# A change to a kernel

A Trainium2 kernel in raw Bass for eight cores. Each change is traced through the code before it is run; then its result is given, and at the end why.

## The inputs

From the reference program:

~~~python
D_MODEL = 1024
BATCH = 32
SEQ = 256
DEPTH = 2
DEC_BATCH = 2
DEC_SEQ = 2048
PAST_LEN = 512
GRID_W = 64
N_MIXERS = 2
N_HEADS = 16
HEAD_DIM = D_MODEL // N_HEADS
N_FOURIER_GROUPS = 4
FOURIER_GROUP = D_MODEL // N_FOURIER_GROUPS
WIN_ROWS_MAX = 8
WIN_COLS = 16
D_FF = -(-8 * D_MODEL // (3 * 256)) * 256
N_FOURIER_LAYERS = (DEPTH + N_MIXERS - 1) // N_MIXERS
N_NA_LAYERS = DEPTH // N_MIXERS
N_NORMS = 4
EPS = 1e-6
Q_BLOCK = 128
NEG_INF = -1e30
def setup_inputs(seed: int = 0) -> dict:
    key = jax.random.key(seed)
    ks = jax.random.split(key, 16)
    f32 = jnp.float32
    n = lambda k, shape, s: (jax.random.normal(k, shape, f32) * s)
    return {
        "x_prompt": n(ks[0], (BATCH, SEQ, D_MODEL), 1.0),
        "x_sample": n(ks[1], (DEC_BATCH, DEC_SEQ, D_MODEL), 1.0),
        "c": n(ks[2], (DEC_BATCH, D_MODEL), 1.0),
        "cache_k": n(ks[3], (DEC_BATCH, N_NA_LAYERS, PAST_LEN, N_HEADS, HEAD_DIM), 1.0),
        "cache_v": n(ks[4], (DEC_BATCH, N_NA_LAYERS, PAST_LEN, N_HEADS, HEAD_DIM), 1.0),
        "c_ctx": n(ks[5], (D_MODEL,), 1.0),
        "ada_w": n(ks[6], (DEPTH, D_MODEL, 6 * D_MODEL), 0.5 * D_MODEL ** -0.5),
        "ada_b": n(ks[7], (DEPTH, 6 * D_MODEL), 0.02),
        "norm_g": 1.0 + n(ks[8], (DEPTH, N_NORMS, D_MODEL), 0.01),
        "fourier_w_out": n(ks[9], (N_FOURIER_LAYERS, D_MODEL, D_MODEL), D_MODEL ** -0.5),
        "na_w_qkv": n(ks[10], (N_NA_LAYERS, D_MODEL, 3 * D_MODEL), D_MODEL ** -0.5),
        "na_rpb": n(ks[11], (N_NA_LAYERS, N_HEADS, 2 * WIN_ROWS_MAX - 1, 2 * WIN_COLS - 1), 0.1),
        "na_w_out": n(ks[12], (N_NA_LAYERS, D_MODEL, D_MODEL), D_MODEL ** -0.5),
        "ffn_w_gate": n(ks[13], (DEPTH, D_MODEL, D_FF), D_MODEL ** -0.5),
        "ffn_w_up": n(ks[14], (DEPTH, D_MODEL, D_FF), D_MODEL ** -0.5),
        "ffn_w_down": n(ks[15], (DEPTH, D_FF, D_MODEL), D_FF ** -0.5),
    }
~~~

## The kernel

This version passes the check below. Parts that the changes do not touch are left out, as marked.

~~~python
import numpy as np
import ml_dtypes
from contextlib import ExitStack
from itertools import chain
import concourse.bass as bass
import concourse.mybir as mybir
from concourse.bass_utils import run_bass_kernel_spmd
F32 = mybir.dt.float32
BF16 = mybir.dt.bfloat16
AF = mybir.ActivationFunctionType
ALU = mybir.AluOpType
D = 1024
DFF = 2816
NFC = 22
# ... lines 15 to 19 left out
class Sig:
# ... lines 21 to 27 left out
    def up(self, key, by=1):
        assert key not in self.seen, (self.name, key)
        self.seen.add(key)
        self.n += by
        self.at[key] = self.n
        return self.sem, by
    def of(self, key):
        if self.counting:
            return self.sem, self.at.get(key, 1)
        return self.sem, self.at[key]
class Ring:
# ... lines 39 to 42 left out
    def begin(self, tiles):
        self.tiles = tiles
        self.taken = 0
    def take(self, name):
        self.idx[name] = self.taken
        self.taken += 1
        return self.tile(name)
    def number(self, name):
        return self.idx.get(name, 0) % self.n
    def tile(self, name):
        return self.tiles[self.number(name)]
    def ended(self, name, sig, key):
        self.end[self.idx.get(name, 0)] = (sig, key)
    def before(self, name):
        i = self.idx.get(name, 0) - self.n
        if i < 0 or i not in self.end:
# ... lines 59 to 65 stand in the diff
    def din(name, shape, dt=F32):
        return nc.dram_tensor(name, list(shape), dt, kind="ExternalInput").ap()
    def dout(name, shape):
        return nc.dram_tensor(name, list(shape), F32, kind="ExternalOutput").ap()
    xT_in = {"p": din("xT_p", (128, 8192)), "so": din("xTo_s", (128, 4096)), "sh": din("xTh_s", (128, 2304))}
    xtok_in = din("xtok_s", (128, 16384))
    cT_in = din("cT", (128, 16))
    adaW = din("adaW", (48, 128, 2048))
    adaB_in = din("adaB", (128, 96))
    gT_in = din("gT", (128, 64))
    fwW = din("fwW", (4, 128, 2048))
    qkW = din("qkW", (8, 128, 2048))
    vW = din("vW", (4, 128, 2048))
    owW = din("owW", (4, 128, 2048))
    guW = din("guW", (44, 128, 2048))
    dW = din("dW", (16, 128, 2816))
# ... lines 82 to 92 left out
    def sb(name, off, shape, dt=BF16):
        t = nc.alloc_sbuf_tensor_at(name, [128] + list(shape), dt, offset=BASE + off)
        return t[(slice(None),) * (1 + len(shape))]
    with ExitStack() as st_:
        banks = [st_.enter_context(nc.psum_tensor("ps%d" % i, [128, 512], F32))[:, :] for i in range(8)]
        sig = {}
        for name in list(SIGS) + ["w8_%d" % i for i in range(4)] + ["wd_%d" % i for i in range(2)] + ["wx_%d" % i for i in range(4)] + \
                ["wdx_%d" % i for i in range(4)] + \
                ["stage_%d" % i for i in range(16)] + ["l_xp%d" % i for i in range(8)] + ["l_d%d" % i for i in range(4)] + ["bm_%d" % i for i in range(4)] + \
                ["ck_%d" % i for i in range(2)] + ["cv_%d" % i for i in range(2)] + ["so_%d" % i for i in range(5)]:
            s = T.setdefault(name, Sig(name))
            s.counting = counting
            s.begin(st_.enter_context(nc.semaphore("s_" + name)))
            sig[name] = s
        def ring(name, tiles):
            r = T.setdefault(("ring", name), Ring(len(tiles)))
            r.begin(tiles)
            return r
        MM, SQ, HT, QT, KT, SG, MSB = (sig[n] for n in ("mm", "sq", "hT", "qT", "kT", "sg", "msb"))
        LNV, RSTD, EVA, EVD, PROD, TN, XUP = (sig[n] for n in ("lnv", "rstd", "evA", "evD", "prod", "tn", "xup"))
# ... lines 113 to 119 stand in the diff
        L_XP = [sig["l_xp%d" % i] for i in range(8)]
        L_D = [sig["l_d%d" % i] for i in range(4)]
        ones = sb("ones", 0, (128,))
        dft256 = sb("dft256", 256, (3, 2, 256))
        bmc = sb("bmc", 256, (512,))
        cT = sb("cT", 3328, (8, 2), F32)
        scT = sb("scT", 3392, (8, 2))
        adaB = sb("adaB", 3424, (2, 48), F32)
        gT = sb("gT", 3808, (8, 8), F32)
        scal = sb("scal", 4064, (8,), F32)
        modT = sb("modT", 4096, (4, 48), F32)
        dv = sb("dv", 4864, (4, 32), F32)
        bbf = sb("bbf", 5376, (2, 8))
        fdc = sb("fdc", 5408, (2, 8), F32)
        xss = sb("xss", 5472, (24,), F32)
        xln = sb("xln", 5568, (24,), F32)
        xrs = sb("xrs", 5664, (24,), F32)
        xsc = sb("xsc", 5760, (4, 4), F32)
        ident = sb("ident", 5824, (128,))
        O_XP, O_XSO, O_XSH, O_W8, O_WD, O_RS = 6144, 38912, 55296, 64512, 80896, 92160
        O_TN, O_SG, O_SQ, O_A, O_B, O_SA, O_SB, O_ACT = 96256, 102400, 106496, 108544, 124928, 141312, 157696, 166912
        eps_v = scal[:, 2:3]
        Xp = sb("Xp", O_XP, (8, 1024), F32)
        Xso = sb("Xso", O_XSO, (8, 512), F32)
        Xsh = sb("Xsh", O_XSH, (8, 288), F32)
        msb_t = {("p", 0): sb("msb_p0", O_A, (8, 512), F32), ("p", 1): sb("msb_p1", O_B, (8, 512), F32),
# ... lines 146 to 151 stand in the diff
        wd = ring("wd", [sb("wd_%d" % i, O_WD + 5632 * i, (NFC, 128)) for i in range(2)])
        wx = ring("wx", [sb("wx%d" % i, O_SB + 4096 * i, (2, 8, 128)) for i in range(2)] +
                  [sb("wx%d" % (2 + i), O_XSH + 4096 * i, (2, 8, 128)) for i in range(2)])
        wdx = ring("wdx", [sb("wdx%d" % i, O_ACT + 22528 + 5632 * i, (NFC, 128)) for i in range(4)])
        rst = ring("rst", [sb("rst%d" % i, O_RS + 2048 * i, (512,), F32) for i in range(2)])
        tn = ring("tn", [sb("tn%d" % i, O_TN + 2048 * i, (512,), F32) for i in range(3)])
        sg = ring("sg", [sb("sg%d" % i, O_SG + 2048 * i, (512,), F32) for i in range(2)])
        sq = ring("sq", [sb("sq%d" % i, O_SQ + 1024 * i, (512,)) for i in range(2)])
        psum = ring("psum", banks[0:4])
        sc = ring("sc", banks[4:6])
        ot = ring("ot", banks[6:7])
        st = ring("st", banks[7:8])
        AB_p = sb("AB_p", O_ACT, (4, 8, 512))
        AB_s = sb("AB_s", O_SA, (16, 800))
        fT_p = [sb("fT_p0", O_ACT + 32768, (8, 512)), sb("fT_p1", O_WD, (8, 512))]
# ... lines 167 to 176 left out
        dftx = sb("dftx", O_SG, (4, 400))
# ... lines 178 to 181 left out
        stg = ring("stg", [sb("stg%d" % i, (O_ACT + 36864 + 2048 * i) if i < 4 else O_SG + 2048, (512,), F32) for i in range(5)])
        rec_p = ring("rec_p", [sb("rec_p%d" % i, O_SG + 1024 * i, (256,), F32) for i in range(2)])
# ... lines 184 to 201 left out
        def outs_of(stg_):
            return (0,) if stg_ in ("s.a", "s.1") else (0, 1)
        def before(stage_):
            return stage_[0] + "." + PREV[stage_[2]]
# ... lines 206 to 209 left out
        def width(g, blk):
            return WID[g][blk]
        def cols(g, blk):
            return slice(OFF[blk], OFF[blk] + WID[g][blk])
        def dvv(l, cd, kind):
            return dv[:, l * 2 + cd, kind * 8:(kind + 1) * 8]
        def mod(l, cd, a, b):
            return modT[:, l * 2 + cd, a:b]
        def gate_vec(stage_):
            l = LAYER[stage_[2]]
            return dvv(l, COND[stage_[0]], 1 if stage_[2] in "fa" else 3)
        def pre_vecs(stage_):
            l, cd = LAYER[stage_[2]], COND[stage_[0]]
            if stage_[2] in "fa":
                return dvv(l, cd, 0), mod(l, cd, 0, 8)
            return dvv(l, cd, 2), mod(l, cd, 24, 32)
        def pre_ring(nxt, blk):
            if nxt == "s.1":
                return sc
# ... lines 229 to 234 stand in the diff
            return [(l, part, j) for j in MODJ]
        def u_tile(P, kind, q):
            i = (P * 2 + kind) * 4 + q
            return U_lo[:, i] if i < 12 else U_hi[:, i - 12]
        def norm_steps(nxt, two):
            return 31 if two else 22
        def local_parts(u):
            if u == 4:
                return ((0, 0, 0, 0, 256), (0, 384, 256, 256, 512))
            if u == 5:
                return ((0, 128, 0, 0, 384), (1, 0, 384, -1, -1))
            return ((0, 256, 0, 128, 512), (1, 128, 384, 384, 512))
        def halo_cols(ap):
            return ap.rearrange("p (r c) -> p r c", c=32)[:, :, 24:32]
        def corner_cols(ap):
# ... lines 250 to 298 left out
        def pe_program(pe):
            def open_in(r, name):
                b = r.take(name)
                ev = r.before(name)
                if ev:
                    pe.wait_ge(*ev)
                return b
            def mods(units):
                for n0 in units:
                    n = ("mod",) + n0
                    wt = w8.take(n)
                    b = open_in(sc, n)
                    if n0 == (0, 0, MODJ[0]):
                        pe.wait_ge(*SCT.of("scT"))
                    pe.wait_ge(*landed(w8, "w8", n))
                    for a in range(2):
                        for dc in range(8):
                            m = pe.matmul(b[:, 2 * a:2 * a + 2], lhsT=wt[:, a, dc], rhs=scT[:, dc],
                                          start=dc == 0, stop=dc == 7)
                    m.then_inc(*MM.up(n))
                    w8.ended(n, MM, n)
                    yield
# ... lines 321 to 329 stand in the diff
                x = (stg_, "pre", blk)
                w = width(stg_[0], blk)
                r = pre_ring(stg_, blk)
                b = open_in(r, x) if c == 0 else r.tile(x)
                pe.wait_ge(*SQ.of(x + (c,)))
                m = pe.matmul(b[:, 0:w], lhsT=ones, rhs=hT_t[stg_[0], blk][:, c], start=c == 0, stop=c == 7)
                if c == 7:
                    m.then_inc(*MM.up(("st",) + x))
            def norm(nxt):
                prev = before(nxt)
                bl = outs_of(prev)
                post_stat(prev, 7, bl[-1])
                yield
                last = nxt[2] == "e"
                for k in range(1, (31 if len(bl) == 2 else 22)):
                    if not last:
# ... lines 346 to 350 left out
            def ffn_up(stg_, step):
                g = stg_[0]
                blks = outs_of(stg_)
                fresh = set(blks)
                def group(fc, wt, half, blk):
                    n = ("gu"[half], stg_, fc, blk)
                    b = open_in(psum, n)
                    w = width(g, blk)
# ... lines 359 to 369 left out
                for fc in range(sk):
                    held[fc] = w8.take(("gu", stg_, fc))
# ... lines 372 to 378 left out
                for fc in range(sk, NFC):
                    wt = up_ring(stg_, fc)[0].take(("gu", stg_, fc))
# ... lines 381 to 384 left out
            def ffn_down(stg_, step):
                g = stg_[0]
                blks = outs_of(stg_)
                prior = None
                for dc in range(8):
                    nd = ("dw", stg_, dc)
                    r, pre = down_ring(stg_, dc)
                    wt = r.take(nd)
                    for blk in blks:
                        n = ("m", stg_, dc, blk)
                        b = open_in(psum, n)
                        w = width(g, blk)
                        pe.wait_ge(*landed(r, pre, nd))
                        for fc in range(NFC):
                            if dc == 0 and (fc == 0 or fc > 17):
                                pe.wait_ge(*PROD.of((stg_, max(fc, 17), blk)))
                            m = pe.matmul(b[:, 0:w], lhsT=wt[:, fc], rhs=act_t[stg_][:, fc, cols(g, blk)],
                                          start=fc == 0, stop=fc == NFC - 1)
# ... lines 403 to 408 left out
            def project(stg_, src, waits, step):
                prior = None
                for jp in range(4):
                    n8 = ("pw", stg_, jp)
                    wt = w8.take(n8)
                    for a in range(2):
                        oc = 2 * jp + a
                        for blk in outs_of(stg_):
                            n = ("m", stg_, oc, blk)
                            b = open_in(psum, n)
                            w = width(stg_[0], blk)
# ... lines 420 to 437 left out
            def shifted(cd):
                n = ("fdc", cd)
                b = open_in(psum, n)
# ... lines 441 to 447 left out
            def over_channels(q, step):
                for tc in range(8):
                    n = ("cd", q, tc)
                    b = open_in(psum, n)
                    blk, o = tc // 4, (tc % 4) * 128
                    for cc in range(2):
                        if tc % 4 == 0:
                            pe.wait_ge(*HP.of((2 * q + cc, blk)))
# ... lines 456 to 459 left out
            def over_tokens(q, step):
                pe.wait_ge(*EVA.of(("cd", q, 6)))
                pe.wait_ge(*EVD.of(("cd", q, 7)))
                for lh in range(2):
                    for blk in range(2):
                        n = ("dft", "p", 2 * q + lh, blk)
                        b = open_in(psum, n)
# ... lines 467 to 474 left out
            def dft_s(step):
                pe.wait_ge(*L_DX.of("dftx"))
                for P in range(2):
                    for t in range(2):
# ... lines 479 to 483 left out
                        for dc in range(8):
                            n = ("dft", "s", P, t, dc)
                            b = open_in(psum, n)
# ... lines 487 to 492 left out
            def channel(step):
# ... lines 494 to 497 left out
                for blk in range(2):
                    w = width("s", blk)
                    for oc in range(8):
                        q, lh = oc // 2, oc % 2
                        n = ("ch", blk, oc)
                        b = open_in(psum, n)
# ... lines 504 to 516 left out
            def heads(stg_, jp, fresh, step):
                g = stg_[0]
                n8 = ("qk", stg_, jp)
                wt = w8.take(n8)
                for a in range(2):
                    oc = 2 * jp + a
                    for blk in ((0, 1) if oc >= 8 else outs_of(stg_)):
                        n = ("qk", stg_, oc, blk)
                        b = open_in(psum, n)
                        w = width(g, blk)
# ... lines 527 to 535 left out
            def values(stg_, vb, step):
                g = stg_[0]
                n8 = ("vw", stg_, vb)
                wt = w8.take(n8).rearrange("p a b c -> p (a b c)").rearrange("p (d n) -> p d n", d=8)
                for tc in range(8 if g == "p" else 7):
                    n = ("v", stg_, vb, tc)
                    b = open_in(psum, n)
                    blk, o = tc // 4, (tc % 4) * 128
                    rows = min(128, width(g, blk) - o)
# ... lines 545 to 551 left out
            def attend_p():
                def scores(x):
# ... lines 554 to 557 left out
                    b0 = open_in(sc, x + (0,))
                    b1 = open_in(sc, x + (1,))
# ... lines 560 to 566 left out
                def weigh(x):
# ... lines 568 to 574 left out
                    else:
                        pe.wait_ge(*OO.of(UNITS_P[i - 1 if i < 7 else i - 2]))
# ... lines 577 to 586 left out
                    for kc in range(2):
                        for h in range(2):
                            po = h * 64
                            m = pe.matmul(b[po:po + 64, 256:512], lhsT=ones[:, 0:64],
# ... lines 591 to 607 left out
            def attend_s():
# ... lines 609 to 612 left out
                for h in range(2):
                    po = h * 64
                    b = open_in(sc, ("cor", h))
# ... lines 616 to 622 left out
                def scores(hp, u):
                    x = ("s", hp, u)
                    b = [open_in(sc, x + (0,)), open_in(sc, x + (1,))]
# ... lines 626 to 645 left out
                def weigh(hp, u):
                    x = ("s", hp, u)
                    pT = pt_s.tile(x)
                    if u == 0:
                        o = open_in(ot, ("s", hp))
                        d = open_in(st, ("s", hp))
# ... lines 652 to 659 left out
                    if u < 4:
# ... lines 661 to 664 left out
                        for h in range(2):
                            po = h * 64
                            m = pe.matmul(d[po:po + 64], lhsT=ones[:, 0:64], rhs=pT[:, h], start=u == 0, stop=False,
                                          skip_group_check=True)
                    else:
                        for kt, ko, c0, q0, q1 in local_parts(u):
# ... lines 671 to 677 left out
                            for h in range(2):
                                po = h * 64
                                dd = halo_cols(d[po:po + 64]) if q0 < 0 else d[po:po + 64, q0:q1]
                                m = pe.matmul(dd, lhsT=ones[:, 0:64], rhs=pT[:, h, c0:c0 + n], start=False, stop=False,
                                              skip_group_check=True)
                    if u == 6:
# ... lines 684 to 688 left out
                        for h in range(2):
                            po = h * 64
                            m = pe.matmul(corner_cols(d[po:po + 64]), lhsT=ones[0:32, 0:64], rhs=pt_c[0:32, h, hp], start=False,
# ... lines 692 to 710 left out
            pe.wait_ge(*CST.of("ones"))
# ... lines 712 to 764 left out
            def out_p(blk):
                yield OO.of(("p", 3, 7))
# ... lines 767 to 776 left out
            def out_s(blk):
                yield OO.of(("s", 7, 1))
# ... lines 779 to 790 left out
        def act_program(act):
            def rstd_of(x):
                n = ("st",) + x
                w = width(x[0][0], x[2])
                t = rst.take(x)[:, 0:w]
                ev = rst.before(x)
                if ev:
                    act.wait_ge(*ev)
                if x[1] == "post":
                    r = post_ring(x[2])
# ... lines 801 to 804 left out
                act.activation(out=t, in_=r.tile(x)[:, 0:w], func=AF.Ln, bias=eps_v, scale=1.0 / D).then_inc(*LNV.up(x))
# ... lines 806 to 808 left out
            def norm(nxt):
                prev = before(nxt)
                g = nxt[0]
                bl = outs_of(prev)
                two = len(bl) == 2
                last = nxt[2] == "e"
                for blk in bl:
                    rstd_of((prev, "post", blk))
                yield
                if last:
# ... lines 819 to 822 left out
                def square(blk, c):
                    x = (nxt, "pre", blk)
                    act.wait_ge(*XUP.of((prev, blk, c)))
                    act.activation(out=hT_t[g, blk][:, c], in_=X(g, c, blk), func=AF.Square).then_inc(*SQ.up(x + (c,)))
                def shift(blk, c):
                    x = (nxt, "pre", blk, c)
                    if blk == 0 and c == 0:
                        act.wait_ge(*BIAS.of(("mod", LAYER[nxt[2]], 0 if nxt[2] == "a" else 1, MODJ[7], 1)))
                    act.wait_ge(*TN.of(x))
                    act.activation(out=hT_t[g, blk][:, c], in_=tn.tile(x)[:, 0:width(g, blk)], func=AF.Identity,
                                   bias=bvec[:, c:c + 1]).then_inc(*HT.up((nxt, blk, c)))
                    tn.ended(x, HT, (nxt, blk, c))
                for k in range(1, (31 if two else 22)):
                    if 0 <= k - 2 < 8:
                        square(0, k - 2)
                    if two and 0 <= k - 10 < 8:
                        square(1, k - 10)
                    if k == 12:
                        rstd_of((nxt, "pre", 0))
                    if k == 21 and two:
                        rstd_of((nxt, "pre", 1))
                    if 0 <= k - 14 < 8:
                        shift(0, k - 14)
# ... lines 846 to 859 stand in the diff
                act.activation(out=t, in_=psum.tile(n)[:, 0:w], func=AF.Square).then_inc(*SQ.up(x))
                act.activation(out=msb_t[stg_[0], blk][:, oc], in_=psum.tile(n)[:, 0:w], func=AF.Copy).then_inc(
                    *MSB.up((stg_, oc, blk)))
                psum.ended(n, MSB, (stg_, oc, blk))
            def ffn_up(stg_, step):
                g = stg_[0]
                blks = outs_of(stg_)
                def group(fc, half, blk):
                    if half == 0:
# ... lines 869 to 874 stand in the diff
                        act.wait_ge(*MM.of(n))
                        if stg_ == "p.1":
                            act.activation(out=t, in_=psum.tile(n)[:, 0:w], func=AF.Tanh, scale=0.5).then_inc(*SG.up(n))
                        else:
                            act.activation(out=t, in_=psum.tile(n)[:, 0:w], func=AF.Silu).then_inc(*SG.up(n))
                            psum.ended(n, SG, n)
                    step()
                sk = 4 if len(blks) == 2 else 0
                for blk in (0, 1):
                    for fc in range(sk):
                        for half in range(2):
                            group(fc, half, blk)
                for fc in range(sk, NFC):
                    for half in range(2):
                        for blk in blks:
                            group(fc, half, blk)
            def ffn_down(stg_, step):
                for dc in range(8):
                    for blk in outs_of(stg_):
                        evac_m(stg_, dc, blk)
                        step()
            def project(stg_, step):
                for oc in range(8):
                    for blk in outs_of(stg_):
                        evac_m(stg_, oc, blk)
                        step()
            def first_norm():
                for c in range(8):
                    act.wait_ge(*L_XP[c].of(c))
                    for blk in range(2):
                        act.activation(out=hT_t["p", blk][:, c], in_=X("p", c, blk), func=AF.Square).then_inc(
                            *SQ.up(("p.f", "pre", blk, c)))
                for blk in range(2):
                    rstd_of(("p.f", "pre", blk))
            def prep_s():
                for q in range(4):
                    i = 4 * q
                    junk = (u_tile(0, 0, q), u_tile(0, 1, q), u_tile(1, 0, q), spare)
                    for k in range(4):
                        act.wait_ge(*sig["stage_%d" % (4 * q + k)].of((q, k)))
# ... lines 915 to 919 left out
                    act.activation(out=xln[:, i:i + 4], in_=xss[:, i:i + 4], func=AF.Ln, bias=eps_v, scale=1.0 / D).then_inc(
# ... lines 921 to 956 left out
            def channel(step):
                for blk in range(2):
                    for oc in range(8):
                        n = ("ch", blk, oc)
                        if oc % 2 == 0:
                            act.wait_ge(*MM.of(n))
                            act.activation(out=fT_s[:, oc, cols("s", blk)], in_=psum.tile(n)[:, 0:width("s", blk)],
# ... lines 964 to 967 left out
            def heads(stg_, jp, step):
                g = stg_[0]
                for a in range(2):
                    oc = 2 * jp + a
                    for blk in ((0, 1) if oc >= 8 else outs_of(stg_)):
                        n = ("qk", stg_, oc, blk)
                        w = width(g, blk)
# ... lines 975 to 985 left out
            def values(stg_, vb, step):
                g = stg_[0]
                for tc in range(8 if g == "p" else 7):
# ... lines 989 to 991 left out
                        act.activation(out=V_p[:, tc, 256 * vb:256 * vb + 256], in_=psum.tile(n)[:, 0:256],
                                       func=AF.Copy).then_inc(*EVA.up(n))
                    if g == "s" and tc < 5:
                        if vb == 0 and tc == 0:
                            for t2 in (3, 4, 5, 6, 7):
                                nv = ("v", "p.a", 3, t2)
                                act.wait_ge(*sig["so_%d" % stg.number(nv)].of(nv))
                        act.wait_ge(*MM.of(n))
                        act.activation(out=V_s[:, tc, 256 * vb:256 * vb + 256], in_=psum.tile(n)[:, 0:256],
                                       func=AF.Copy).then_inc(*EVA.up(n))
                        psum.ended(n, EVA, n)
                    step()
            def attend_p():
                def recip(x):
                    t = rec_p.take(x)
# ... lines 1007 to 1012 stand in the diff
                    act.activation(out=t, in_=t, func=AF.Exp, scale=-1.0).then_inc(*REC.up(x))
                prior = None
                for vb in range(4):
                    for seq in range(4):
                        for hp in (2 * vb, 2 * vb + 1):
                            x = ("p", seq, hp)
                            t = pt_p.take(x)
                            ev = pt_p.before(x)
                            if ev:
                                act.wait_ge(*ev)
                            act.wait_ge(*MM.of(("sc",) + x))
                            for h in range(2):
                                act.activation(out=t[:, h], in_=sc.tile(x + (h,)), func=AF.Exp).then_inc(*PT.up(x + (h,)))
                                sc.ended(x + (h,), PT, x + (h,))
                            yield
# ... lines 1028 to 1034 left out
            def attend_s():
# ... lines 1036 to 1042 left out
                for hp in range(8):
                    for u in range(7):
                        x = ("s", hp, u)
                        t = pt_s.take(x)
                        ev = pt_s.before(x)
# ... lines 1048 to 1121 left out
            act.activation(out=xln[:, 0:1], in_=xss[:, 0:1], func=AF.Ln, bias=eps_v, scale=1.0 / D).then_inc(*XLN.up("table"))
# ... lines 1123 to 1125 left out
        def dve_program(dve):
            def mods(units):
                for n0 in units:
# ... lines 1129 to 1137 left out
                    for cd in range(2):
                        dve.tensor_tensor(out=mod(l, cd, o, o + 2), in0=bv[:, :, cd], in1=adaB[:, l, o:o + 2],
                                          op=ALU.add).then_inc(*BIAS.up(n + (cd,)))
                    sc.ended(n, BIAS, n + (1,))
                    if j == MODJ[3]:
                        dve.wait_ge(*BIAS.of(n + (1,)))
                        o = part * 24
                        for cd in range(2):
                            dve.scalar_tensor_tensor(out=dvv(l, cd, 2 * part), in0=mod(l, cd, o + 8, o + 16), scalar=1.0,
                                                     in1=gT[:, l * 4 + 2 * part], op0=ALU.add,
# ... lines 1148 to 1155 left out
            def norm(nxt):
                prev = before(nxt)
                g = nxt[0]
                bl = outs_of(prev)
                two = len(bl) == 2
                last = nxt[2] == "e"
# ... lines 1162 to 1166 left out
                def tail(blk, c):
                    x = (prev, "post", blk)
                    w = width(g, blk)
# ... lines 1170 to 1173 left out
                    t = tn.take(n)[:, 0:w]
                    ev = tn.before(n)
# ... lines 1176 to 1181 left out
                    dve.scalar_tensor_tensor(out=X(g, c, blk), in0=t, scalar=gtg[:, c:c + 1], in1=X(g, c, blk),
                                             op0=ALU.mult, op1=ALU.add).then_inc(*XUP.up((prev, blk, c)))
                    tn.ended(n, XUP, (prev, blk, c))
                def scale(blk, c):
                    x = (nxt, "pre", blk)
                    w = width(g, blk)
# ... lines 1188 to 1190 left out
                    t = tn.take(n)[:, 0:w]
                    ev = tn.before(n)
# ... lines 1193 to 1198 left out
                for k in range(1, (31 if two else 22)):
# ... lines 1200 to 1203 left out
                    if not last:
# ... lines 1205 to 1212 left out
            def ffn_up(stg_, step):
                g = stg_[0]
                blks = outs_of(stg_)
                def group(fc, half, blk):
                    if half == 1:
                        n = ("u", stg_, fc, blk)
                        ng = ("g", stg_, fc, blk)
                        w = width(g, blk)
                        t = sg.tile(ng)[:, 0:w]
                        a = act_t[stg_][:, fc, cols(g, blk)]
                        dve.wait_ge(*SG.of(ng))
                        if stg_ == "p.1":
                            if fc == 15 and blk == 0:
                                dve.wait_ge(*MM.of(("pv", "s", 7, 6)))
                            dve.scalar_tensor_tensor(out=t, in0=t, scalar=1.0, in1=psum.tile(ng)[:, 0:w], op0=ALU.add,
# ... lines 1228 to 1231 left out
                            dve.scalar_tensor_tensor(out=a, in0=t, scalar=0.5, in1=psum.tile(n)[:, 0:w], op0=ALU.mult,
                                                     op1=ALU.mult).then_inc(*PROD.up((stg_, fc, blk)))
                        else:
                            dve.wait_ge(*MM.of(n))
                            dve.tensor_tensor(out=a, in0=t, in1=psum.tile(n)[:, 0:w], op=ALU.mult).then_inc(
                                *PROD.up((stg_, fc, blk)))
                        psum.ended(n, PROD, (stg_, fc, blk))
                        sg.ended(ng, PROD, (stg_, fc, blk))
                    step()
                sk = 4 if len(blks) == 2 else 0
                for blk in (0, 1):
                    for fc in range(sk):
                        for half in range(2):
                            group(fc, half, blk)
                for fc in range(sk, NFC):
# ... lines 1247 to 1255 stand in the diff
                    next(m00, None)
                avec = pre_vecs("p.f")[0]
                dve.wait_ge(*DVEC.of((0, 0, "a", 0)))
                for c in range(8):
                    for blk in range(2):
                        x = ("p.f", "pre", blk)
                        if c == 0:
                            dve.wait_ge(*RSTD.of(x))
                        dve.scalar_tensor_tensor(out=hT_t["p", blk][:, c], in0=X("p", c, blk), scalar=avec[:, c:c + 1],
                                                 in1=rst.tile(x), op0=ALU.mult, op1=ALU.mult).then_inc(*HP.up((c, blk)))
                        if c == 7:
                            rst.ended(x, HP, (c, blk))
            def shift_tables():
                dve.wait_ge(*BIAS.of(("mod", 0, 0, MODJ[7], 1)))
                for cd in range(2):
# ... lines 1271 to 1278 left out
            def prep_s():
                for q in range(4):
# ... lines 1281 to 1288 left out
                    for k, src, term, plus in ((1, c, a, fold), (3, d, b, c)):
# ... lines 1290 to 1295 left out
                        dve.scalar_tensor_tensor(out=plus, in0=src, scalar=xsc[:, q, col:col + 1], in1=term,
                                                 op0=ALU.mult, op1=ALU.add).then_inc(*XUV.up((q, k, 0)))
                        dve.scalar_tensor_tensor(out=term, in0=src, scalar=xsc[:, q, 2 + col:3 + col], in1=term,
                                                 op0=ALU.mult, op1=ALU.add).then_inc(*XUV.up((q, k, 1)))
                        yield
                    dve.wait_ge(*XUV.of((q, 3, 1)))
                    for P in range(2):
# ... lines 1303 to 1305 left out
                        for kind in range(2):
                            s = 3 + (P + kind) % 2
                            dve.scalar_tensor_tensor(out=u_tile(P, kind, q), in0=v, scalar=scal[:, s:s + 1], in1=u,
                                                     op0=ALU.mult, op1=ALU.add).then_inc(*XU.up((q, P, kind)))
# ... lines 1310 to 1318 left out
            def over_tokens(q, step):
                for lh in range(2):
                    for blk in range(2):
# ... lines 1322 to 1327 left out
                        dve.tensor_scalar(out=fT_p[blk][:, oc, 0:512:256], in0=psum.tile(n)[:, 0:512:256], scalar1=fdc[:, 0, oc:oc + 1],
                                          scalar2=None, op0=ALU.add).then_inc(*DCF.up(("p", oc, blk)))
# ... lines 1330 to 1342 left out
            def channel(step):
                shifted(1, scal[:, 0:1])
                for blk in range(2):
                    w = width("s", blk)
                    for oc in range(8):
                        n = ("ch", blk, oc)
                        if oc % 2:
                            dve.wait_ge(*MM.of(n))
                            dve.tensor_copy(out=fT_s[:, oc, cols("s", blk)], in_=psum.tile(n)[:, 0:w]).then_inc(*EVD.up(n))
                            if blk == 1:
                                psum.ended(n, EVD, n)
                        if blk == 0:
                            dve.wait_ge(*(EVD if oc % 2 else EVA).of(n))
                            dve.tensor_scalar(out=fT_s[:, oc, 0:1], in0=psum.tile(n)[:, 0:1], scalar1=fdc[:, 1, oc:oc + 1],
                                              scalar2=None, op0=ALU.add).then_inc(*DCF.up(("s", oc)))
                            psum.ended(n, DCF, ("s", oc))
                        step()
# ... lines 1360 to 1365 stand in the diff
                for a in range(2):
                    oc = 2 * jp + a
                    for blk in ((0, 1) if oc >= 8 else outs_of(stg_)):
                        n = ("qk", stg_, oc, blk)
                        if oc >= 8 and g == "p":
                            t = stg.take(n)
                            ev = stg.before(n)
                            if ev:
                                dve.wait_ge(*ev)
                            dve.wait_ge(*KT.of((stg_, oc - 8, blk)))
                            dve.tensor_copy(out=t, in_=psum.tile(n)).then_inc(*STG.up(n))
                            psum.ended(n, STG, n)
                        elif oc >= 8:
                            dve.wait_ge(*MM.of(n))
                            dve.tensor_copy(out=kT_s[blk][:, oc - 8], in_=psum.tile(n)[:, 0:width(g, blk)]).then_inc(
# ... lines 1381 to 1383 left out
            def values(stg_, vb, step):
                g = stg_[0]
                for tc in range(8 if g == "p" else 7):
                    n = ("v", stg_, vb, tc)
                    if g == "p":
# ... lines 1389 to 1391 left out
                        t = stg.take(n)
                        ev = stg.before(n)
# ... lines 1394 to 1399 left out
                    elif tc >= 5:
                        if vb == 0 and tc == 5:
                            for t2 in (3, 4, 5, 6, 7):
                                nv = ("v", "p.a", 3, t2)
                                dve.wait_ge(*sig["so_%d" % stg.number(nv)].of(nv))
# ... lines 1405 to 1410 left out
            def attend_p():
                def finish(x):
                    _, seq, hp = x
                    dve.wait_ge(*REC.of(x))
                    dve.tensor_tensor(out=qT_p[:, hp, seq * 256:(seq + 1) * 256], in0=bank_p(x)[:, 0:256], in1=rec_p.tile(x),
                                      op=ALU.mult).then_inc(*OO.up(x))
                    rec_p.ended(x, OO, x)
# ... lines 1418 to 1429 left out
            def attend_s():
                yield
                def recip(hp, half):
                    n = ("s", hp, half)
                    if half == 0:
                        rec_s.take(("s", hp))
# ... lines 1436 to 1438 left out
                def finish(hp):
                    for half in range(2):
# ... lines 1441 to 1443 left out
                        dve.tensor_tensor(out=qT_s[:, hp, h], in0=ot.tile(("s", hp))[:, h], in1=rec_s.tile(("s", hp))[:, h],
                                          op=ALU.mult).then_inc(*OO.up(n))
                    ot.ended(("s", hp), OO, ("s", hp, 1))
                    st.ended(("s", hp), OO, ("s", hp, 1))
                for hp in range(8):
                    for u in range(7):
# ... lines 1450 to 1453 left out
                        if u >= 4:
                            x = ("s", hp, u)
                            for h in range(2):
# ... lines 1457 to 1461 left out
                                dve.tensor_tensor(out=b, in0=b, in1=bm.tile((hp, h))[:, u - 4], op=ALU.add).then_inc(
# ... lines 1463 to 1553 left out
        def pool_program(pool):
            def load8(name, src):
                ev = w8.before(name)
                if ev:
                    pool.wait_ge(*ev)
                pool.dma_start(out=w8.tile(name), in_=src.rearrange("p (a b c) -> p a b c", a=2, b=8)).then_inc(
                    *sig["w8_%d" % w8.number(name)].up(name, 16))
# ... lines 1561 to 1564 left out
            def ffn_up(stg_, step):
                l = LAYER[stg_[2]]
                blks = outs_of(stg_)
                sk = 4 if len(blks) == 2 else 0
                for fc in range(sk):
                    load8(("gu", stg_, fc), guW[l * NFC + fc])
                for _ in range(4 * sk):
                    step()
                for fc in range(sk, NFC):
                    load8(("gu", stg_, fc), guW[l * NFC + fc])
                    for _ in range(2 * len(blks)):
                        step()
            def load_down(stg_, dc):
                name = ("dw", stg_, dc)
                r, pre = down_ring(stg_, dc)
                ev = r.before(name)
                if ev:
                    pool.wait_ge(*ev)
                pool.dma_start(out=r.tile(name), in_=dW[LAYER[stg_[2]] * 8 + dc].rearrange("p (a b) -> p a b", a=NFC)).then_inc(
                    *sig["%s_%d" % (pre, r.number(name))].up(name, 16))
            def ffn_down(stg_, step):
                for dc in range(8):
                    load_down(stg_, dc)
                    for blk in outs_of(stg_):
                        step()
            def last_up(lo, hi):
                for fc in range(lo, hi):
# ... lines 1592 to 1595 left out
                    ev = r.before(name)
                    if ev:
                        pool.wait_ge(*ev)
                    pool.dma_start(out=r.tile(name), in_=guW[NFC + fc].rearrange("p (a b c) -> p a b c", a=2, b=8)).then_inc(
                        *sig["%s_%d" % (pre, r.number(name))].up(name, 16))
                    yield
            def attend_s():
                def pair(hp):
                    ck.take(hp)
                    ev = ck.before(hp)
                    if ev:
                        pool.wait_ge(*ev)
                    pool.dma_start(out=ck.tile(hp), in_=ckT_in[hp]).then_inc(*sig["ck_%d" % ck.number(hp)].up(hp, 16))
                    cv.take(hp)
                    ev = cv.before(hp)
                    if ev:
                        pool.wait_ge(*ev)
                    pool.dma_start(out=cv.tile(hp), in_=cv_in[hp].rearrange("p (a b) -> p a b", a=4)).then_inc(
                        *sig["cv_%d" % cv.number(hp)].up(hp, 16))
                    for h in range(2):
                        n = (hp, h)
                        bm.take(n)
                        ev = bm.before(n)
                        if ev:
                            pool.wait_ge(*ev)
                        pool.dma_start(out=bm.tile(n), in_=BM_in[2 * hp + h].rearrange("p (a b) -> p a b", a=3)).then_inc(
                            *sig["bm_%d" % bm.number(n)].up(n, 16))
# ... lines 1623 to 1637 left out
            pool.memset(ones, 1.0).then_inc(*CST.up("ones"))
# ... lines 1639 to 1710 left out
        def sp_program(sp):
# ... lines 1712 to 1718 left out
            for q in range(4):
                if q == 2:
                    sp.wait_ge(*HP.of((7, 1)))
# ... lines 1722 to 1727 left out
                for k in range(4):
                    sp.dma_start(out=stage[4 * q + k], in_=xtok_in[:, (4 * q + k) * 1024:(4 * q + k + 1) * 1024]).then_inc(
                        *sig["stage_%d" % (4 * q + k)].up((q, k), 16))
# ... lines 1731 to 1735 left out
            for vb in range(4):
                for oc in (8 + 2 * vb, 9 + 2 * vb):
                    for blk in range(2):
# ... lines 1739 to 1741 left out
                        sp.dma_start(out=kT_out[:, hp * 1024 + blk * 512:hp * 1024 + (blk + 1) * 512], in_=stg.tile(n)).then_inc(
                            *sig["so_%d" % stg.number(n)].up(n, 16))
                        stg.ended(n, sig["so_%d" % stg.number(n)], n)
                for tc in range(8):
                    n = ("v", "p.a", vb, tc)
                    sp.wait_ge(*STG.of(n))
                    sp.dma_start(out=v_out[:, tc * 1024 + vb * 256:tc * 1024 + (vb + 1) * 256], in_=stg.tile(n)[:, 0:256]).then_inc(
                        *sig["so_%d" % stg.number(n)].up(n, 16))
                    stg.ended(n, sig["so_%d" % stg.number(n)], n)
# ... lines 1751 to 1759 left out
            for tc in (3, 4, 5, 6, 7):
                n = ("v", "p.a", 3, tc)
                sp.wait_ge(*sig["so_%d" % stg.number(n)].of(n))
# ... lines 1763 to 1861 left out
def kernel(x_prompt, x_sample, c, cache_k, cache_v, c_ctx, ada_w, ada_b, norm_g,
# ... lines 1863 to 1881 left out
    for l in range(2):
        g = ffn_w_gate[l].reshape(8, 128, NFC, 128)
        u = ffn_w_up[l].reshape(8, 128, NFC, 128)
        gu.append(np.stack([g, u], axis=0).transpose(3, 2, 0, 1, 4).reshape(NFC, 128, 2048))
    shared["guW"] = np.ascontiguousarray(np.concatenate(gu, axis=0))
    dws = []
    for l in range(2):
        w = ffn_w_down[l].reshape(NFC, 128, 8, 128)
        dws.append(w.transpose(2, 1, 0, 3).reshape(8, 128, NFC * 128))
# ... lines 1891 to 1931 left out
~~~

## The check

Each version is built for the chip and then run in the instruction-level simulator with its race detector on. The run must end, and the outputs must be finite and agree with the reference within bounds. A version can fail by a data race, a semaphore race, a deadlock, NaN or inf, wrong values, a read of memory that it has not written, or a refusal by the build. The simulator fills memory that was never written with NaN and refuses most reads of bytes that still belong to an earlier tile. The race detector takes semaphore waits and drains, with what follows from them, as order. Queue order serves between TensorE's matmuls and transposes, except in the row-tile case below; on another engine it does not order a compute instruction's write after an earlier compute instruction's read, whatever the distance. It also counts as data races, when nothing orders them, two engines on one PSUM bank and 32-partition quadrant, reads included; two matmuls from different row tiles of one tiling mode into one bank and quadrant; and two Pool instructions in which different Q7 cores both read or both write the same 16 partitions, the cores being counted from each operand's start partition. A wait on an engine's compute instruction covers its earlier compute instructions. Most reads of SBUF or PSUM bytes last written under another tensor's name are refused, padding included.

## Change 1, to the kernel above

~~~diff
--- before.py
+++ after.py
@@ -59,7 +59,7 @@
             return None
         sig, key = self.end[i]
         return sig.of(key)
-SIGS = ("mm", "sq", "hT", "qT", "kT", "sg", "sgd", "kTs", "hp", "bsum", "msb", "lnv", "rstd", "evA", "evD", "prod", "tn", "xup", "bias", "dvec",
+SIGS = ("mm", "sq", "acc", "hT", "qT", "kT", "sg", "sgd", "kTs", "hp", "bsum", "msb", "lnv", "rstd", "evA", "evD", "prod", "tn", "xup", "bias", "dvec",
         "ca", "bbf", "fdc", "dcfix", "pT", "lnr", "rec", "oO", "stg", "xn", "xsq", "xln", "xrs", "xab", "xuv", "xu", "xsc",
         "cst", "sct", "l_c", "l_g", "l_b", "l_s", "l_f", "l_xo", "l_xh", "l_dx", "l_bmc", "out")
 def emit(nc, T, counting):
@@ -113,7 +113,7 @@
         BIAS, DVEC, CAS, BBF, FDC, DCF = (sig[n] for n in ("bias", "dvec", "ca", "bbf", "fdc", "dcfix"))
         PT, LNR, REC, OO, STG = (sig[n] for n in ("pT", "lnr", "rec", "oO", "stg"))
         XN, XSQ, XLN, XRS, XAB, XUV, XU, XSC = (sig[n] for n in ("xn", "xsq", "xln", "xrs", "xab", "xuv", "xu", "xsc"))
-        HP = sig["hp"]
+        HP, ACC = sig["hp"], sig["acc"]
         CST, SCT, SGD, KTS, BSUM = sig["cst"], sig["sct"], sig["sgd"], sig["kTs"], sig["bsum"]
         L_C, L_G, L_B, L_S, L_F, L_XO, L_XH, L_DX, L_BMC, OUT = (
             sig[n] for n in ("l_c", "l_g", "l_b", "l_s", "l_f", "l_xo", "l_xh", "l_dx", "l_bmc", "out"))
@@ -146,6 +146,7 @@
                  ("s", 0): sb("msb_s0", O_SA, (8, 512), F32), ("s", 1): sb("msb_s1", O_SB, (8, 288), F32)}
         hT_t = {("p", 0): sb("hT_p0", O_A, (8, 512)), ("p", 1): sb("hT_p1", O_B, (8, 512)),
                 ("s", 0): sb("hT_s0", O_SA, (8, 512)), ("s", 1): sb("hT_s1", O_SB, (8, 288))}
+        acc = [sb("acc%d" % i, O_SG + 2048 * i, (512,), F32) for i in range(2)]
         act_t = {"p.0": sb("act_p0", O_ACT, (NFC, 1024)), "s.0": sb("act_s0", O_ACT, (NFC, 800)),
                  "p.1": sb("act_p1", O_ACT, (NFC, 1024)), "s.1": sb("act_s1", O_ACT, (NFC, 512))}
         w8 = ring("w8", [sb("w8_%d" % i, O_W8 + 4096 * i, (2, 8, 128)) for i in range(4)])
@@ -229,6 +230,8 @@
             return ot if blk else st
         def post_ring(blk):
             return ot if blk else st
+        def summed(stg_):
+            return {"p.f": None, "s.1": 6}.get(stg_, 7)
         def landed(r, pre, name):
             return sig["%s_%d" % (pre, r.number(name))].of(name)
         def mod_units(l, part):
@@ -321,9 +324,15 @@
             def post_stat(stg_, c, blk):
                 x = (stg_, "post", blk)
                 w = width(stg_[0], blk)
-                b = open_in(post_ring(blk), x) if c == 0 else post_ring(blk).tile(x)
-                pe.wait_ge(*SQ.of(x + (c,)))
-                pe.matmul(b[:, 0:w], lhsT=ones, rhs=sq.tile(x + (c,))[:, 0:w], start=c == 0,
+                first = summed(stg_) or 0
+                if c < first:
+                    return
+                b = open_in(post_ring(blk), x) if c == first else post_ring(blk).tile(x)
+                if c == summed(stg_):
+                    pe.wait_ge(*ACC.of(x + (c,)))
+                else:
+                    pe.wait_ge(*SQ.of(x + (c,)))
+                pe.matmul(b[:, 0:w], lhsT=ones, rhs=sq.tile(x + (c,))[:, 0:w], start=c == first,
                           stop=c == 7).then_inc(*MM.up(("ps",) + x + (c,)))
                 sq.ended(x + (c,), MM, ("ps",) + x + (c,))
             def pre_stat(stg_, c, blk):
@@ -846,14 +855,29 @@
                     if two and 0 <= k - 23 < 8:
                         shift(1, k - 23)
                     yield
+            def free_sum(stg_, blk):
+                if stg_[2] in "01":
+                    for b in outs_of(stg_):
+                        act.wait_ge(*PROD.of((stg_, NFC - 1, b)))
+                    if stg_ == "p.1" and blk == 0:
+                        act.wait_ge(*ACC.of(("s.a", "post", 0, 7)))
+                if stg_ == "p.a" and blk == 1:
+                    act.wait_ge(*OO.of(("p", 3, 7)))
+                    for tc in range(3, 8):
+                        nv = ("v", "p.a", 3, tc)
+                        act.wait_ge(*sig["so_%d" % stg.number(nv)].of(nv))
             def evac_m(stg_, oc, blk):
                 n = ("m", stg_, oc, blk)
                 x = (stg_, "post", blk, oc)
                 w = width(stg_[0], blk)
-                t = sq.take(x)[:, 0:w]
-                ev = sq.before(x)
-                if ev:
-                    act.wait_ge(*ev)
+                if oc == 0 and summed(stg_):
+                    t = acc[blk][:, 0:w]
+                    free_sum(stg_, blk)
+                else:
+                    t = sq.take(x)[:, 0:w]
+                    ev = sq.before(x)
+                    if ev:
+                        act.wait_ge(*ev)
                 act.wait_ge(*MM.of(n))
                 if stg_ == "p.f" and oc == 4 and blk == 0:
                     act.wait_ge(*XU.of((1, 1, 1)))
@@ -869,6 +893,10 @@
                         n = ("g", stg_, fc, blk)
                         w = width(g, blk)
                         t = sg.take(n)[:, 0:w]
+                        if fc == 0 and blk == 0:
+                            last = {"p.0": "s.f", "s.0": "p.0", "p.1": "p.a", "s.1": "p.1"}[stg_]
+                            for b in outs_of(last):
+                                act.wait_ge(*ACC.of((last, "post", b, 7)))
                         ev = sg.before(n)
                         if ev:
                             act.wait_ge(*ev)
@@ -1007,6 +1035,8 @@
                     ev = rec_p.before(x)
                     if ev:
                         act.wait_ge(*ev)
+                    else:
+                        act.wait_ge(*ACC.of(("s.0", "post", 0, 7)))
                     act.wait_ge(*MM.of(("pv",) + x))
                     act.activation(out=t, in_=bank_p(x)[:, 256:512], func=AF.Ln).then_inc(*LNR.up(x))
                     act.wait_ge(*LNR.of(x))
@@ -1247,9 +1277,24 @@
                     for half in range(2):
                         for blk in blks:
                             group(fc, half, blk)
+            def add_square(stg_, c, blk):
+                x = (stg_, "post", blk)
+                w = width(stg_[0], blk)
+                last = summed(stg_)
+                if not 0 < c <= last:
+                    return
+                q = sq.tile(x + (c,))[:, 0:w]
+                dve.wait_ge(*SQ.of(x + (c,)))
+                if c > 1:
+                    dve.wait_ge(*ACC.of(x + (c - 1,)))
+                dve.tensor_tensor(out=q if c == last else acc[blk][:, 0:w], in0=acc[blk][:, 0:w], in1=q,
+                                  op=ALU.add).then_inc(*ACC.up(x + (c,)))
+                if c < last:
+                    sq.ended(x + (c,), ACC, x + (c,))
             def ffn_down(stg_, step):
                 for dc in range(8):
                     for blk in outs_of(stg_):
+                        add_square(stg_, dc, blk)
                         step()
             def first_norm(m00):
                 for _ in range(4):
@@ -1360,6 +1405,8 @@
             def project(stg_, step):
                 for oc in range(8):
                     for blk in outs_of(stg_):
+                        if summed(stg_):
+                            add_square(stg_, oc, blk)
                         step()
             def heads(stg_, jp, step):
                 g = stg_[0]
~~~

### Trace

1. The diff, hunk by hunk.
   - `SIGS`, `ACC`: one new semaphore, "acc".
   - `acc`: two fp32 tiles at `O_SG` and `O_SG + 2048`.
   - `summed`: None for p.f, 6 for s.1, 7 for every other stage.
   - `post_stat` (PE): skips columns below `first`; the column at `summed` waits on ACC instead of SQ.
   - `free_sum`, `evac_m` (ACT): column 0 of a summed stage squares into `acc[blk]`, with no `sq.take`.
   - ACT `ffn_up`: the first sg take waits on an earlier stage's last ACC.
   - ACT `recip` in `attend_p`: when there is no previous holder, waits on ACC of s.0, block 0, column 7.
   - `add_square` (DVE): called from `ffn_down` and `project`.

2. Does the ones-matmul still see every column? For `summed` = 7, ACT writes column 0 to acc. DVE runs c = 1: acc + q into acc. It continues to c = 6, and c = 7 writes acc + q into the bf16 sq tile. PE returns for c = 0..6, and at c = 7 opens the bank with start and stop both true. For s.1, DVE runs c = 1..5 into acc and c = 6 into sq; PE takes c = 6 with start and c = 7 with stop, the latter waiting on SQ. For p.f `first` is 0 and all eight columns go through SQ as before. Each square is counted once. One bf16 rounding of the partial total is of the same kind as the earlier rounding of each square.

3. The sq ring has 2 slots. With column 0 gone from the takes, (c=1, blk 0) and (c=1, blk 1) take two successive slots. Columns below `last` end on ACC, column `last` on MM through `post_stat`. Could the ACT wait on `sq.before` circle back? Column (2,0) waits on ACC of (1,0). DVE issues that before its add of (1,1), needing only SQ of (1,0) and the column-0 square. `add_square` for c ≤ 1 has no ACC wait, and its SQ wait on column 1 covers the earlier ACT square of column 0. For c > 1 the ACC wait closes the read after write on DVE itself. No cycle shows: DVE's k-th add precedes its k-th step, just as ACT's k-th evacuation precedes ACT's.

4. Operands: ACT writes fp32 SBUF from PSUM. DVE reads fp32 acc and bf16 sq, both in SBUF at partition 0, and writes SBUF. All are legal. No SBUF is added, because the offsets already belong to other tiles.

5. Those other tiles are the real question. `acc[0]` covers `O_SG`..+2048: sg slot 0, both `rec_p` tiles (1024 bytes each) and the start of `dftx` (4·400·2 = 3200 bytes). `acc[1]` covers sg slot 1, `stg` tile 4 and the rest of `dftx`. Each stage whose column 0 writes acc needs the previous holder's readers to be finished.

6. s.f: the holder is `dftx`, read by the PE in `dft_s`. `evac_m` waits `MM.of(n)` of the s.f projection, which follows `channel` and `dft_s` on the PE. The Trainium skill's TensorE page states that matmuls start and complete in program order, so that wait covers the reads.

7. p.0 and s.0: `free_sum` waits `PROD.of((stg_, NFC - 1, b))` for both blocks, and the last PROD is the last sg read. Closed. The first sg writes of p.0 wait for ACC of s.f, c = 7, which covers the last acc read.

8. p.a: block 0 overlays `rec_p`, last read by `finish(("p", 3, 7))`. `free_sum` waits on OO only for blk == 1. Does block 0 have the order? `out_p` begins `yield OO.of(("p", 3, 7))` whatever the block, which fits the projection's `waits`; then MM of the block 0 group carries it. Block 1 overlays `stg` tile 4, and the loop over tc 3..7 waits for the output DMAs of all five slots.

9. p.1: `free_sum` waits PROD of fc 21 for both blocks, and ACC of (s.a, 0, 7) for block 0. That last wait places the s.a projection before `ffn_down("p.1")`. It also falls after `ffn_up("p.1")` starts: DVE at fc = 15 of p.1 waits `MM.of(("pv", "s", 7, 6))`, so s.a's attention runs beside that `ffn_up`. `ffn_up` and `project` take `step` as main-line routines, so the s.a projection follows `ffn_up("p.1")` and its sg uses.

10. s.a: in `free_sum`, `"a"` is not in "01" and the name is not p.a, so no wait is emitted. `evac_m("s.a", 0, 0)` writes `acc[0]`, sg slot 0, after only `MM.of(("m", "s.a", 0, 0))`. Who last reads slot 0? p.0 and s.0 take 44 sg tiles each, so p.1 starts on slot 0. Its ("g", p.1, 21, 0) is its take number 42, even, slot 0. DVE reads it twice: the first `scalar_tensor_tensor` rewrites t in place, and the second (`in0=t`) increments PROD (p.1, 21, 0).

11. Does ACT learn of PROD (21, 0) another way? Its own latest sg waits are for g(21,0) and g(21,1), on PROD (20,0) and (20,1). Through PE: the m group's `open_in(psum, n)` takes the bank four back. The takes are g(21,0), g(21,1), u(21,0), u(21,1), m, so the bank is that of g(21,0). In the p.1 branch ACT does not end it (`psum.ended` is only in the else). DVE ends it in lines left out between the two operations; the "sgd" semaphore fits an end at the first one, so the bank would be released before the PROD operation reads t.

12. Through attention: `out_s` yields `OO.of(("s", 7, 1))`. DVE's fc 15 wait on the last pv means the PE has finished attention about 62 steps into the 88 of `ffn_up`, with only a few psum banks of lead. DVE's `finish(7)` would then be issued well before fc 21, so it does not cover PROD (21,0). Any further yields of `out_s` and the left-out main lines cannot be checked; the printed ones give no later order.

13. So DVE's read of sg slot 0 in PROD (21,0) and ACT's Square into `acc[0]` touch the same bytes on different engines with no wait between them. The eight projection matmuls probably make the read finish first in time, so values would survive, but the detector counts order, not time.

14. Other places: `rec_p` first takes wait ACC (s.0, 0, 7), after the last acc[0] read. s.1's sg waits on p.1's ACC, and s.1's own `free_sum` waits PROD. Both close.

15. Weighing: arithmetic, rings and waits hold for six of the seven summed stages. The s.a stage is the only acc writer that follows sg use without a PROD wait. The forecast is a data race between ACT and DVE on `O_SG`; doubt remains only over left-out lines.

Verdict before the run: it fails with a data race (chance of passing: 24 in 100).

### Result

The version failed with a data race.

~~~text
RaceCondition: Single-core race (core 0)
WRITE(acc0_71) without proper synchronization with prior op READ(sg0_96) which is DVE instruction #906, but this WRITE is only synchronized with DVE instructions through #905.
Prior Instruction I-13828 : DVE TensorScalarPtr out=[dt.bfloat16@act_p1_75_set+21504:[[22528, 128], [1, 512]]] in=[dt.float32@sg0_96_set:[[512, 128], [1, 512]], 0.5, dt.float32@ps0_set:[[512, 128], [1, 512]]] op0=AluOpType.mult reverse0=False op1=AluOpType.mult reverse1=False apply_transpose=False is_tensor_scalar_addr=False is_scalar_tensor_tensor=True is_tensor_tensor_scan=False negate_second_output=False  update:S[s_prod]++1
Current Instruction I-11600 : ACT Activation out=[dt.float32@acc0_71_set:[[512, 128], [1, 512]]] in=[dt.float32@ps2_set:[[512, 128], [1, 512]], 0, 1, 0] func=ActivationFunctionType.Square  update:S[s_sq]++1
~~~

## Trying a fix

Steps 10 to 13 found it: READ(sg0_96), DVE #906, is the `in0=t` read that raises PROD for ("p.1", 21, 0). WRITE(acc0_71) is the column-0 Square of s.a, ordered only through #905, likely the in-place operation before it. `free_sum` must wait on that PROD.

~~~diff
--- before.py
+++ after.py
@@ -862,4 +862,6 @@
                     if stg_ == "p.1" and blk == 0:
                         act.wait_ge(*ACC.of(("s.a", "post", 0, 7)))
+                if stg_ == "s.a":
+                    act.wait_ge(*PROD.of(("p.1", NFC - 1, 0)))
                 if stg_ == "p.a" and blk == 1:
                     act.wait_ge(*OO.of(("p", 3, 7)))
~~~

ACT now waits for the last read of sg slot 0 before Square writes `acc[0]`; s.a has only block 0, so slot 1 needs nothing. A deadlock would need PROD (21, 0) to depend on the s.a evacuation, but the message already shows ACT ordered behind #905, and #906 needs only its matmul. The other overlays close on printed waits. What remains is a second race, hidden by the first, that rests on left-out main lines. Chance of passing: 86 in 100.

The patched version passed the check.

The run confirms that one wait on PROD for ("p.1", 21, 0) clears the message with no deadlock; nothing was run on a chip. It cures the fault and keeps the whole change; ACT now holds that square, and what it issues after it, until the last read is done. Two phrases of the forecast go too far: "needs only its matmul" (#906 also reads the rewritten t) and "close on printed waits" (p.a block 0 leans on left-out lines).

## Why change 1 failed

Deciding rule, from the check: between engines only semaphore waits and drains, with what follows from them, count as order, and a wait on one instruction covers nothing after it. Before change 1 ACT wrote this square into the sq ring, which shares no bytes with sg.

On a chip the overlap has no guard, and the Trainium skill's overview calls unsynchronised access to one memory a real hazard. The m matmuls probably outlast the read; harm is not run and stays unclear.

The trace in hindsight. The forecast was right. Step 10 decided it, naming the exact pair; step 13 gave the missing order.

Step 15 is false in "the only acc writer that follows sg use without a PROD wait": `free_sum` gives p.a no PROD wait either, though its acc writes follow s.0's sg use. For p.a the printed waits are on OO and the output DMAs.

Recounted and sound: take index 42, slot 0; 62 of 88 steps; seven summed stages.

Steps 6, 8, 9, 11 and 12 leaned on left-out lines. The first result settles two doubts: its bound fits the early bank release of step 11, and no unseen yield of step 12 covers the last read. The patched version leaves the closures of steps 6, 8 and 14 untouched.

To carry over. When a new tile is laid over an existing ring's bytes, list for every stage that writes it the last accesses to those bytes on other tiles, and check that the write is ordered after each one's completion, by its own wait, for a compute instruction also by a wait on a later compute instruction of the same engine, or through a chain of waits or drains. A bank freed by an earlier instruction on the same engine covers only up to that instruction.
